# Unequal token split in the last down projection and final norm, with their scratch tiles moved to existing rings

A Trainium2 kernel in Tile, reviewed for correctness before it was run.

## The reference

~~~python
import jax, jax.numpy as jnp
from jax import lax
import numpy as np
D_MODEL = 1024
BATCH = 1
SEQ = 512
DEPTH = 2
N_META = 16
CHUNK = 64
EPS = 1e-6
HG_HEADS = 4
HG_DIM = 128
HG_WIDTH = HG_HEADS * HG_DIM
RET_HEADS = 4
RET_DK = 32
RET_DV = 64
RET_QK_WIDTH = RET_HEADS * RET_DK
RET_V_WIDTH = RET_HEADS * RET_DV
ROPE_BASE = 10000.0
LRU_WIDTH = 256
LRU_BLOCKS = 4
LRU_BLOCK = LRU_WIDTH // LRU_BLOCKS
LRU_CONV = 4
LRU_C = 8.0
D_MIX = HG_WIDTH + RET_V_WIDTH + LRU_WIDTH
IN_SIZES = (HG_WIDTH, HG_WIDTH, HG_WIDTH, HG_WIDTH,
            RET_QK_WIDTH, RET_QK_WIDTH, RET_V_WIDTH, RET_V_WIDTH,
            LRU_WIDTH, LRU_WIDTH)
IN_COLS = sum(IN_SIZES)
IN_SPLITS = tuple(int(s) for s in np.cumsum(IN_SIZES)[:-1])
D_FF = 2816
FFN_CONV = 3
kernel_name = "hymba_hgrn2_retention_rglru_convffn"
def rmsnorm(x, g):
    xf = x.astype(jnp.float32)
    y = xf * lax.rsqrt(jnp.mean(xf * xf, axis=-1, keepdims=True) + EPS)
    return (y * g.astype(jnp.float32)).astype(x.dtype)
def head_groupnorm(o, g):
    of = o.astype(jnp.float32)
    mu = jnp.mean(of, axis=-1, keepdims=True)
    var = jnp.mean(jnp.square(of - mu), axis=-1, keepdims=True)
    return ((of - mu) * lax.rsqrt(var + EPS) * g.astype(jnp.float32)).astype(o.dtype)
def causal_dwconv(x, w, b):
    width, ch = w.shape
    y = lax.conv_general_dilated(
        x, w[:, None, :].astype(x.dtype), window_strides=(1,), padding=[(width - 1, 0)],
        dimension_numbers=('NWC', 'WIO', 'NWC'), feature_group_count=ch)
    return y + b.astype(x.dtype)
def split_heads(a, n):
    bsz, t, _ = a.shape
    return a.reshape(bsz, t, n, -1).transpose(0, 2, 1, 3)
def merge_heads(a):
    bsz, h, t, d = a.shape
    return a.transpose(0, 2, 1, 3).reshape(bsz, t, h * d)
def to_chunks(a, pad):
    bsz, h, _, d = a.shape
    a = jnp.pad(a, ((0, 0), (0, 0), (pad, 0), (0, 0)))
    return a.reshape(bsz, h, -1, CHUNK, d).transpose(2, 0, 1, 3, 4)
def from_chunks(o, pad):
    n, bsz, h, c, d = o.shape
    return o.transpose(1, 2, 0, 3, 4).reshape(bsz, h, n * c, d)[:, :, pad:]
def hgrn2_chunked(q, k, v, log_f):
    bsz, h, t, dk = q.shape
    dv = v.shape[-1]
    pad = (-t) % CHUNK
    qc, kc, vc, gc = (to_chunks(a, pad) for a in (q, k, v, log_f))
    causal = jnp.tril(jnp.ones((CHUNK, CHUNK), dtype=bool))[:, :, None]
    def step(state, inp):
        qi, ki, vi, gi = inp
        b = jnp.cumsum(gi.astype(jnp.float32), axis=-2)
        diff = b[:, :, :, None, :] - b[:, :, None, :, :]
        decay = jnp.exp(jnp.where(causal, diff, -jnp.inf))
        scores = jnp.einsum('bhtd,bhtsd,bhsd->bhts', qi, decay, ki)
        o = jnp.einsum('bhts,bhse->bhte', scores, vi) + \
            jnp.einsum('bhtd,bhde->bhte', qi * jnp.exp(b), state)
        b_last = b[:, :, -1:, :]
        state = jnp.exp(b_last[:, :, 0, :])[..., None] * state + \
            jnp.einsum('bhsd,bhse->bhde', ki * jnp.exp(b_last - b), vi)
        return state, o
    s0 = jnp.zeros((bsz, h, dk, dv), jnp.float32)
    _, o = lax.scan(step, s0, (qc, kc, vc, gc))
    return from_chunks(o, pad)
def retention_chunked(q, k, v, log_gamma):
    bsz, h, t, dk = q.shape
    dv = v.shape[-1]
    pad = (-t) % CHUNK
    qc, kc, vc = (to_chunks(a, pad).transpose(1, 2, 0, 3, 4) for a in (q, k, v))
    idx = jnp.arange(CHUNK, dtype=jnp.float32)
    lg = log_gamma[:, None]
    rel = idx[:, None] - idx[None, :]
    dmat = jnp.where(rel >= 0, jnp.exp(lg[:, :, None] * jnp.maximum(rel, 0.0)), 0.0)
    scores = jnp.einsum('bhntd,bhnsd->bhnts', qc, kc) * dmat[None, :, None]
    intra = jnp.einsum('bhnts,bhnse->bhnte', scores, vc)
    w_state = jnp.exp(lg * (CHUNK - 1 - idx))
    kv = jnp.einsum('bhnsd,bhnse->nbhde', kc * w_state[None, :, None, :, None], vc)
    chunk_decay = jnp.exp(log_gamma * CHUNK)[None, :, None, None]
    def step(state, kv_n):
        return chunk_decay * state + kv_n, state
    _, r_prev = lax.scan(step, jnp.zeros((bsz, h, dk, dv), jnp.float32), kv)
    w_q = jnp.exp(lg * (idx + 1.0))
    inter = jnp.einsum('bhntd,nbhde->bhnte', qc * w_q[None, :, None, :, None], r_prev)
    o = (intra + inter).transpose(2, 0, 1, 3, 4)
    return from_chunks(o, pad)
def rope(x, cos, sin):
    x1, x2 = jnp.split(x, 2, axis=-1)
    return jnp.concatenate([x1 * cos - x2 * sin, x1 * sin + x2 * cos], axis=-1)
def rg_lru(x, gate_a_w, gate_a_b, gate_i_w, gate_i_b, lam):
    bsz, t, w = x.shape
    xb = x.reshape(bsz, t, LRU_BLOCKS, LRU_BLOCK)
    r = jax.nn.sigmoid(jnp.einsum('btnd,nde->btne', xb, gate_a_w).reshape(bsz, t, w) + gate_a_b)
    i = jax.nn.sigmoid(jnp.einsum('btnd,nde->btne', xb, gate_i_w).reshape(bsz, t, w) + gate_i_b)
    log_a = -LRU_C * r.astype(jnp.float32) * jax.nn.softplus(-lam.astype(jnp.float32))
    a = jnp.exp(log_a)
    u = jnp.sqrt(-jnp.expm1(2.0 * log_a)) * (i * x)
    def combine(c1, c2):
        a1, b1 = c1
        a2, b2 = c2
        return a1 * a2, a2 * b1 + b2
    _, hseq = lax.associative_scan(combine, (a, u), axis=1)
    return hseq.astype(x.dtype)
def hybrid_mixer(h, w_in, lb, hg_norm_g, ret_norm_g, lru_conv_w, lru_conv_b,
                 gate_a_w, gate_a_b, gate_i_w, gate_i_b, lru_lambda, w_out, cos, sin):
    proj = jnp.einsum('btd,dc->btc', h, w_in)
    hq, hf, hi, hg, rq, rk, rv, rg, lx, ly = jnp.split(proj, IN_SPLITS, axis=-1)
    z = hf.astype(jnp.float32)
    log_f = jnp.logaddexp(jnp.log(lb), jnp.log1p(-lb) + jax.nn.log_sigmoid(z))
    k_hg = (1.0 - lb) * jax.nn.sigmoid(-z)
    q_hg = jax.nn.silu(hq) * HG_DIM ** -0.5
    o_hg = hgrn2_chunked(split_heads(q_hg, HG_HEADS), split_heads(k_hg, HG_HEADS),
                         split_heads(hi, HG_HEADS), split_heads(log_f, HG_HEADS))
    o_hg = merge_heads(rmsnorm(o_hg, hg_norm_g)) * jax.nn.silu(hg)
    log_gamma = jnp.log1p(-jnp.exp2(-5.0 - jnp.arange(RET_HEADS, dtype=jnp.float32)))
    q_r = rope(split_heads(rq, RET_HEADS), cos, sin)
    k_r = rope(split_heads(rk, RET_HEADS), cos, sin) * RET_DK ** -0.5
    o_ret = retention_chunked(q_r, k_r, split_heads(rv, RET_HEADS), log_gamma)
    o_ret = merge_heads(head_groupnorm(o_ret, ret_norm_g)) * jax.nn.silu(rg)
    xc = causal_dwconv(lx, lru_conv_w, lru_conv_b)
    o_lru = rg_lru(xc, gate_a_w, gate_a_b, gate_i_w, gate_i_b, lru_lambda) * jax.nn.gelu(ly)
    merged = jnp.concatenate([o_hg, o_ret, o_lru], axis=-1)
    return jnp.einsum('btc,cd->btd', merged, w_out)
def conv_glu_ffn(h, w_up, conv_w, conv_b, w_down):
    u = causal_dwconv(jnp.einsum('btd,df->btf', h, w_up), conv_w, conv_b)
    gate, val = jnp.split(u, 2, axis=-1)
    return jnp.einsum('btf,fd->btd', jax.nn.silu(gate) * val, w_down)
def setup_inputs(seed: int = 0) -> dict:
    key = jax.random.key(seed)
    ks = jax.random.split(key, 24)
    f32 = jnp.float32
    def nrm(k, shape, scale):
        return scale * jax.random.normal(k, shape, f32)
    a_c = jax.random.uniform(ks[10], (DEPTH, LRU_WIDTH), f32, 0.9, 0.999)
    s = a_c ** (1.0 / LRU_C)
    return {
        "x": nrm(ks[0], (BATCH, SEQ, D_MODEL), 1.0),
        "meta_tokens": nrm(ks[1], (N_META, D_MODEL), 1.0),
        "norm_mix_g": 1.0 + nrm(ks[2], (DEPTH, D_MODEL), 0.02),
        "w_in": nrm(ks[3], (DEPTH, D_MODEL, IN_COLS), D_MODEL ** -0.5),
        "hg_lb_logits": nrm(ks[4], (DEPTH, HG_WIDTH), 0.1),
        "hg_norm_g": 1.0 + nrm(ks[5], (DEPTH, HG_DIM), 0.02),
        "ret_norm_g": 1.0 + nrm(ks[6], (DEPTH, RET_DV), 0.02),
        "lru_conv_w": nrm(ks[7], (DEPTH, LRU_CONV, LRU_WIDTH), LRU_CONV ** -0.5),
        "lru_conv_b": nrm(ks[8], (DEPTH, LRU_WIDTH), 0.01),
        "lru_gate_a_w": nrm(ks[9], (DEPTH, LRU_BLOCKS, LRU_BLOCK, LRU_BLOCK), LRU_BLOCK ** -0.5),
        "lru_gate_a_b": nrm(ks[11], (DEPTH, LRU_WIDTH), 0.01),
        "lru_gate_i_w": nrm(ks[12], (DEPTH, LRU_BLOCKS, LRU_BLOCK, LRU_BLOCK), LRU_BLOCK ** -0.5),
        "lru_gate_i_b": nrm(ks[13], (DEPTH, LRU_WIDTH), 0.01),
        "lru_lambda": jnp.log(s) - jnp.log1p(-s),
        "w_out": nrm(ks[14], (DEPTH, D_MIX, D_MODEL), D_MIX ** -0.5),
        "norm_ffn_g": 1.0 + nrm(ks[15], (DEPTH, D_MODEL), 0.02),
        "ffn_w_up": nrm(ks[16], (DEPTH, D_MODEL, 2 * D_FF), D_MODEL ** -0.5),
        "ffn_conv_w": nrm(ks[17], (DEPTH, FFN_CONV, 2 * D_FF), FFN_CONV ** -0.5),
        "ffn_conv_b": nrm(ks[18], (DEPTH, 2 * D_FF), 0.01),
        "ffn_w_down": nrm(ks[19], (DEPTH, D_FF, D_MODEL), D_FF ** -0.5),
        "final_norm_g": 1.0 + nrm(ks[20], (D_MODEL,), 0.02),
    }
def reference(x, meta_tokens, norm_mix_g, w_in, hg_lb_logits, hg_norm_g, ret_norm_g,
              lru_conv_w, lru_conv_b, lru_gate_a_w, lru_gate_a_b, lru_gate_i_w, lru_gate_i_b,
              lru_lambda, w_out, norm_ffn_g, ffn_w_up, ffn_conv_w, ffn_conv_b, ffn_w_down,
              final_norm_g):
    bsz = x.shape[0]
    meta = jnp.broadcast_to(meta_tokens[None].astype(x.dtype), (bsz, N_META, x.shape[-1]))
    h = jnp.concatenate([meta, x], axis=1)
    t = h.shape[1]
    pos = jnp.arange(t, dtype=jnp.float32)
    theta = ROPE_BASE ** (-jnp.linspace(0.0, 1.0, RET_DK // 2, dtype=jnp.float32))
    ang = pos[:, None] * theta[None, :]
    cos, sin = jnp.cos(ang), jnp.sin(ang)
    lb_all = jnp.cumsum(jax.nn.softmax(hg_lb_logits.astype(jnp.float32), axis=0), axis=0)
    lb_all = lb_all - lb_all[0:1]
    for l in range(DEPTH):
        h = h + hybrid_mixer(rmsnorm(h, norm_mix_g[l]), w_in[l], lb_all[l], hg_norm_g[l],
                             ret_norm_g[l], lru_conv_w[l], lru_conv_b[l], lru_gate_a_w[l],
                             lru_gate_a_b[l], lru_gate_i_w[l], lru_gate_i_b[l], lru_lambda[l],
                             w_out[l], cos, sin).astype(h.dtype)
        h = h + conv_glu_ffn(rmsnorm(h, norm_ffn_g[l]), ffn_w_up[l], ffn_conv_w[l],
                             ffn_conv_b[l], ffn_w_down[l]).astype(h.dtype)
    return rmsnorm(h, final_norm_g)[:, N_META:]
_drawn_inputs = setup_inputs
def setup_inputs(seed=0):
    import zlib
    import numpy as np
    out = dict(_drawn_inputs(seed))
    spreads = {}
    factors = {'hg_lb_logits': 8.0,
     'hg_norm_g': 4.603,
     'ret_norm_g': 6.436,
     'lru_gate_a_b': 64.0,
     'lru_gate_i_b': 64.0,
     'norm_ffn_g': 2.734,
     'ffn_conv_b': 5.629,
     'final_norm_g': 8.699,
     'lru_conv_b': 5.655}
    for name, (base, spread) in spreads.items():
        noise = np.random.default_rng([zlib.crc32(name.encode()), seed]).standard_normal(out[name].shape)
        drawn = base * np.exp(spread * noise) if base else spread * noise
        out[name] = __import__('jax').numpy.asarray(drawn.astype(out[name].dtype))
    for name, factor in factors.items():
        out[name] = (out[name] * factor).astype(out[name].dtype)
    return out
~~~

## The kernel before

This version passed the check below.

Parts that the change does not touch are left out, as marked.

~~~python
import math
from contextlib import ExitStack, nullcontext
import numpy as np
import concourse.bass as bass
import concourse.tile as tile
from concourse import mybir
from concourse._compat import with_exitstack
F32 = mybir.dt.float32
F32R = mybir.dt.float32r
I32 = mybir.dt.int32
AF = mybir.ActivationFunctionType
ALU = mybir.AluOpType
AX = mybir.AxisListType
PSUM = bass.MemoryType.PSUM
P = 128
D = 1024
KD = D // P
SEQ = 512
META = 16
T = SEQ + META
TP = 560
CH = 112
NCH = 5
DEPTH = 2
HH = 4
EPS = 1e-6
NIN = 26
NFF = 22
GROUPS = ((0, 4), (4, 8), (8, 12), (12, 16), (16, 22))
SUMS = {1: (0, 1, 2, 3)}
FAST = range(4, 22)
DOWNS = ((), (2, 2, 2, 2), (2, 2, 2, 2), (2, 2, 2, 2), (2, 2, 1, 1, 1, 1))
TM = 7
Q0 = 12
MAXH = 2
TB = 10
HN = 264
LRU_WAIT = 15.8
NORM_WAIT = 4.36
URGENT = {'h': 400, 'r': 400, 'n': 400, 'f': 400}
RET_WAIT = 0.2
LEVEL_WAIT = 2.8
W_BT = 1.13
W_ST = 2.46
W_PV = 1.8
W_QX = 0.88
W_VC = 0.97
W_KT = 1.04
W_NH = 4.74
W_RN = 6.55
W_DIA = 1.58
W_VT = 0.11
H_WAIT = 1.21
B_WAIT = 6.31
ORDER = 'x0 h0 h2 x1 h1 r y0 y1 h3 g0 s0 s1 g1 g2 g3'
ORDER1 = 'x0 h0 h2 x1 h1 r y0 y1 h3 g0 s0 s1 g1 g2 g3'
W_NB = 0.9
W_NA = 2.8
N0_WAIT = 1.3
NWARM = 13
NWARM2 = 4
NWARM3 = 4
CON_WAIT = 14.0
JOINT = 2
RW = CH + CH // 2
K_M1, K_M2, K_M4A, K_M4B, K_M8, K_M16A, K_M16B, NMK = 0, 56, 112, 168, 224, 280, 328, 376
HALVES = ((0, 264), (264, 264))
M_HQ, M_HF, M_HI, M_HG, M_RQ, M_RK, M_RV, M_RG, M_LX, M_LY = 0, 4, 8, 12, 16, 17, 18, 20, 22, 24
C_GMIX, C_GFFN, C_GFIN = 0, 8, 16
C_HGG, C_RETG = 24, 25
C_CW, C_CB, C_BA, C_BI = 26, 34, 36, 38
C_FW = 40
C_FB = C_FW + 3 * 2 * NFF
NPAR = C_FB + 2 * NFF
X_B11, X_B21, X_B22, X_T1, X_T2, X_T3, X_T4 = range(7)
C_LAM, C_LB = 0, 2 * DEPTH
NPRE = C_LB + 4 * DEPTH
K_ID, K_CEN, K_DIAG, K_CAUS, K_KVM, K_HEAD, K_G112 = 0, 128, 256, 368, 480, 736, 740
NKON = 742
@with_exitstack
def hybrid_trunk_kernel(ctx, tc, x, w_in, w_out, w_up, w_down, par, pre_in, lru_w, kon, msk, rope, out):
    nc = tc.nc
    V, S, G, PE = nc.vector, nc.scalar, nc.gpsimd, nc.tensor
    const = ctx.enter_context(tc.tile_pool(name="const", bufs=1))
    wpool = ctx.enter_context(tc.tile_pool(name="wpool", bufs=4))
    tpool = ctx.enter_context(tc.tile_pool(name="tpool", bufs=1))
    ps_mm = ctx.enter_context(tc.tile_pool(name="ps_mm", bufs=4, space=PSUM))
    ps_mx = ctx.enter_context(tc.tile_pool(name="ps_mx", bufs=4, space=PSUM))
    uid = [0]
    def nm(s):
        uid[0] += 1
        return f"{s}_{uid[0]}"
    def big(tag="t", bufs=None, shape=(P, TP), dt=F32):
        if tag == "t":
            return own(tag, n_t[0], shape, dt)
        return tpool.tile(list(shape), dt, tag=tag, name=nm(tag), bufs=bufs)
    n_t = [TB]
    phase = [None]
    def own(tag, bufs, shape, dt=F32):
        return phase[0].tile(list(shape), dt, tag=tag, name=nm(tag), bufs=bufs)
    def half(tag="hs", bufs=4):
        return tpool.tile([P, 264], F32, tag=tag, name=nm(tag), bufs=bufs)
    clk = [0.0]
    live = []
    queued = []
    done = set()
    def mm(o, a, b, start=True, stop=True, **kw):
        PE.matmul(o, a, b, start=start, stop=stop, **kw)
        n = 1
        for d in b.shape[1:]:
            n *= d
        clk[0] += (n / 2400 + 0.003) if b.dtype == F32R else (4 * max(n, 64) / 2400 + 0.006)
    def tr(o, a, n=P):
        PE.transpose(o, a, ident[0:n, 0:n])
        clk[0] += 0.22
    def launch(key, gen, wait):
        queued.append([gen, clk[0] + wait, key])
    def tick():
        heads = sum(1 for m in live if m[2][0] == "h")
        for m in list(queued):
            if m[2][0] == "h":
                if heads >= MAXH:
                    continue
                heads += 1
            queued.remove(m)
            live.append(m)
        for m in list(live):
            if clk[0] >= m[1]:
                try:
                    with tc.high_priority(URGENT[m[2][0]]) if m[2][0] in URGENT else nullcontext():
                        d = next(m[0])
                    m[1] = d + clk[0]
                except StopIteration:
                    live.remove(m)
                    done.add(m[2])
    def finish(key):
        while key not in done:
            clk[0] += 0.3
            tick()
    def mx():
        return ps_mx.tile([P, 512], F32, tag="mx", name=nm("mx"))
    hT = const.tile([P, KD, T], F32, tag="hT", name="hT")
    xh = const.tile([P, KD, T], F32R, tag="xh", name="xh")
    xl = const.tile([P, KD, T], F32R, tag="xl", name="xl")
    kc = const.tile([P, NKON], F32, tag="kc", name="kc")
    mk = const.tile([P, NMK], I32, tag="mk", name="mk")
    pr = [const.tile([P, NPAR], F32, tag=f"pr{l}", name=f"pr{l}") for l in range(DEPTH)]
    gw = [const.tile([P, 4, P], F32, tag=f"gw{l}", name=f"gw{l}") for l in range(DEPTH)]
    pre = const.tile([P, NPRE], F32, tag="pre", name="pre")
    mean0 = const.tile([P, 1], F32, tag="mean0", name="mean0")
    ones = const.tile([P, P], F32, tag="ones", name="ones")
    eps = const.tile([P, 1], F32, tag="eps", name="eps")
    one = const.tile([P, 1], F32, tag="one", name="one")
    neg = const.tile([P, 1], F32, tag="neg", name="neg")
    lbt = const.tile([P, 3, HH], F32, tag="lbt", name="lbt")
    lru_c = [const.tile([P, 2], F32, tag=f"lc{l}", name=f"lc{l}") for l in range(DEPTH)]
# ... lines 157 to 173 left out
    for l in range(DEPTH):
# ... lines 175 to 178 left out
        for g, (k0, k1) in enumerate(GROUPS):
            rows = iter(range(KD))
            for i, j in enumerate(range(k0, k1)):
                down = [next(rows) for _ in range(DOWNS[g][i] if g else 0)]
                if j in FAST:
# ... lines 184 to 186 left out
                    for q, m in enumerate(down):
                        plain(w_down[l, m, :, slice(*GROUPS[g - 1]), :], 4, "rd")
                        if q == 0:
                            items.append(("c", ri, KD))
# ... lines 191 to 200 left out
    def fetch(upto):
        while n_raw[0] <= min(upto, len(raw_src) - 1):
            i = n_raw[0]
            src, kn, ring = raw_src[i]
            if ring == "raw":
                r = wpool.tile([P, KD * P], F32, tag="raw", name=nm("raw"), bufs=3)
            else:
                r = own("rd", 2, (P, 4 * P))
            nc.sync.dma_start(r[:, 0:kn * P].rearrange("p (k c) -> p k c", c=P), src)
            raws[i] = (r, kn)
            n_raw[0] += 1
    def wtiles():
        return (wpool.tile([P, KD * P], F32R, tag="wh", name=nm("wh")),
                wpool.tile([P, KD * P], F32R, tag="wl", name=nm("wl")))
    def cut_in_two(src, n, c=None, by_dma=False):
        wh, wl = wtiles()
        h, l_, = wh[:, 0:n], wl[:, 0:n]
# ... lines 218 to 221 left out
    def prep(upto):
        while n_prep[0] <= min(upto, len(items) - 1):
# ... lines 224 to 235 left out
            else:
# ... lines 237 to 243 left out
                else:
                    s = own("ss", 2, (P, 4 * HN))
                    p0, p1 = (s[:, o * hn:(o + 1) * hn].rearrange("p (a c) -> p a c", c=P) for o in range(2))
                    if kind == "b":
# ... lines 248 to 255 left out
            n_prep[0] += 1
    def product(w, xs, t0, n, ks, ps, first, last):
        wh, wl = w
        for a, k in enumerate(ks):
            hi, lo = xs[k](t0, n)
            c = slice(k * P, (k + 1) * P)
            mm(ps[:, 0:n], wh[:, c], hi, start=(first and a == 0), stop=False)
            mm(ps[:, 0:n], wh[:, c], lo, start=False, stop=False)
            mm(ps[:, 0:n], wl[:, c], hi, start=False, stop=(last and a == len(ks) - 1))
            if a % 2 == 1:
                tick()
    def run_units(todo, xs, halves, ks=None, first=0, last=0, between=None, late=0, joint=0):
# ... lines 268 to 271 left out
        while i < n:
            if i == 0 and first:
                b = min(first, n)
            elif last and i == n - last:
                b = last
            else:
                b = 1
            blocks.append(range(i, i + b))
            i += b
        for blk in blocks:
            ws = {}
            for hi_, (t0, cn) in enumerate(halves):
                split_k = late if (late and blk[0] == 0 and hi_ == 0) else 0
                held = {}
                if joint and blk[0] == 0:
                    t0, cn = halves[hi_]
                    for u in blk[:joint]:
                        if u not in ws:
                            ws[u] = take()
                        held[u] = ps_mm.tile([P, 512], F32, tag="mm", name=nm("mm"))
# ... lines 292 to 295 left out
                    for u in held:
                        todo[u][1](hi_, t0, cn, held[u])
                for u in blk:
                    if u in held:
# ... lines 300 to 302 left out
                    if len(todo[u]) > 3:
                        t0, cn = todo[u][3][hi_]
                    ps = ps_mm.tile([P, 512], F32, tag="mm", name=nm("mm"))
                    if split_k:
                        held[u] = ps
                        product(ws[u], xs, t0, cn, ks[:-split_k], ps, True, False)
                        continue
                    product(ws[u], xs, t0, cn, ks, ps, True, True)
                    if todo[u][0] is not None:
                        finish(todo[u][0])
                    todo[u][1](hi_, t0, cn, ps)
                for u in held if split_k else ():
                    product(ws[u], xs, t0, cn, ks[-split_k:], held[u], False, True)
                    todo[u][1](hi_, t0, cn, held[u])
                if len(blk) > 1 and between is not None:
                    between(blk, hi_)
            for u in blk:
                if todo[u][2] is not None:
# ... lines 321 to 326 left out
    def pair_products(xs, kp, n, evac, between):
        def q(v, x, ps, first):
            for a in range(kp):
                hi, lo = xs(a, x)
                mm(ps[:, 0:n], v[0](a), hi, start=(first and a == 0), stop=False, skip_group_check=True)
                mm(ps[:, 0:n], v[0](a), lo, start=False, stop=False, skip_group_check=True)
                mm(ps[:, 0:n], v[1](a), hi, start=False, stop=(a == kp - 1), skip_group_check=True)
                tick()
        def part(w, o):
# ... lines 336 to 338 left out
        ba, bb, bc = mx(), *(ps_mm.tile([P, 512], F32, tag="mm", name=nm("mm")) for _ in range(2))
# ... lines 340 to 346 left out
        evac("q5", bb)
        q(part(w, kp), X_T2, ba, False)
        evac("u", ba)
        between(0)
        w = take()
        q(part(w, 0), X_B22, bb, False)
        evac("c12", bb)
        q(part(w, kp), X_T3, ba, False)
        evac("v", ba)
        between(1)
        q(part(take(), 0), X_T4, ba, False)
        evac("c21", ba)
    def split(src, hi, lo, by_dma=False):
        S.copy(hi, src)
        if by_dma:
# ... lines 362 to 365 left out
    accs = {}
    def norm_sq(k, t0, n, apart=False):
        if k == 0 or apart and k == KD - 1:
            a = half("acc", 3) if k == 0 else half("hs")
            accs.setdefault(t0, []).append(a)
            S.activation(a[:, 0:n], hT[:, k, t0:t0 + n], AF.Square)
# ... lines 372 to 381 left out
    def rstd(terms, n):
# ... lines 383 to 385 left out
        for a, t in enumerate(terms):
            for i in range(m):
                mm(ps[0:w, 8 * i + a:8 * i + a + 1], t[:, i * w:(i + 1) * w], mean0[:, 0:1])
        ss, sd, rs = (big("sm", 9, (P, 20)) for _ in range(3))
        V.tensor_reduce(ss[0:w, 0:m], ps[0:w, 0:8 * m].rearrange("p (i a) -> p i a", a=8)[:, :, 0:len(terms)],
                        axis=AX.X, op=ALU.add)
        S.activation(sd[0:w, 0:m], ss[0:w, 0:m], AF.Sqrt, bias=eps[0:w], scale=1.0)
        V.reciprocal(rs[0:w, 0:m], sd[0:w, 0:m])
        dg = half("dg", 1)
# ... lines 395 to 408 left out
    def norm_emit(l, col, t0, n, k, rs):
# ... lines 410 to 412 left out
        split(y[:, 0:n], xh[:, k, t0:t0 + n], xl[:, k, t0:t0 + n])
    def norm_split(l, col, t0, n):
        yield from norm_rest(t0, n, lambda k, rs: norm_emit(l, col, t0, n, k, rs))
    def norm_later(key, f, *a):
        launch(key, f(*a), NORM_WAIT if key[2] and key[0] == 'n' else N0_WAIT)
    def whole(hi, lo):
# ... lines 419 to 432 left out
    def hgrn_tiles(q0):
        d = {k: big() for k in ("P", "B", "A", "vT")}
        d["Q"] = own("rr", 3, (P, NCH, RW))
        G.memset(d["P"][:, T:TP], 1.0)
        G.memset(d["Q"][:, NCH - 1, T - (NCH - 1) * CH:CH], 0.0)
# ... lines 438 to 461 left out
    def hgrn(l, h, d, on):
        Pf, B, rr, A, vT = d["P"], d["B"], d["Q"], d["A"], d["vT"]
        a3 = A[:, :].rearrange("p (c t) -> p c t", t=CH)
        b3 = B[:, :].rearrange("p (c t) -> p c t", t=CH)
        sc = own("sc", 2, (CH, NCH, CH))
        vc = own("vc", 2, (CH, NCH, P))
        bt = own("bt", 1, (CH, NCH - 1, P))
        Tb = own("tb", 2, (P, 560))
        p3 = Pf[:, :].rearrange("p (c t) -> p c t", t=CH)
        t2, t4, t8, t16, t32, t64, tot = (
# ... lines 472 to 494 left out
        yield W_DIA
        ss = scores(RW)
        grow(b3, 56, 1, p3, 0)
        grow(a3, 56, 1, p3, 1)
        mul(t2, decays(p3, 56, 0), decays(p3, 56, 1))
        for cs, k, s_ in ss:
            mul(sc[:, cs, :], s_[:, :, 0:CH], m_diag.unsqueeze(1).to_broadcast([CH, k, CH]))
            put(cs, k, s_[:, :, CH:RW], 56, 1, K_M1)
        rr = own("rr", 3, (P, NCH, RW))
        S.copy(rr[:, :, 0:56].rearrange("p c (n h) -> p c n h", h=2), blocks(a3, 28, 2, 1))
        grow(a3, 28, 2, t2, 1)
# ... lines 506 to 518 left out
        yield LEVEL_WAIT
        ss = scores(168)
        grow(b3, 28, 2, t2, 0)
        grow(b3, 14, 4, t4, 0)
        grow(a3, 14, 4, t4, 1)
        mul(t8, decays(t4, 14, 0), decays(t4, 14, 1))
        for cs, k, s_ in ss:
            put(cs, k, s_[:, :, 0:56], 28, 2, K_M2)
            put(cs, k, s_[:, :, 56:112], 14, 4, K_M4A)
            put(cs, k, s_[:, :, 112:168], 14, 4, K_M4B)
        rr = own("rr", 3, (P, NCH, RW))
        S.copy(rr[:, :, 0:56].rearrange("p c (n h) -> p c n h", h=8), blocks(a3, 7, 8, 1))
        grow(a3, 7, 8, t8, 1)
# ... lines 532 to 536 left out
        yield LEVEL_WAIT
        ss = scores(152)
        grow(b3, 7, 8, t8, 0)
        grow(b3, 3, 16, t16, 0)
        grow(a3, 3, 16, t16, 1)
        mul(t32[:, :, 0:3], decays(t16, 3, 0), decays(t16, 3, 1))
        V.tensor_copy(t32[:, :, 3], t16[:, :, 6])
        for cs, k, s_ in ss:
            put(cs, k, s_[:, :, 0:56], 7, 8, K_M8)
            put(cs, k, s_[:, :, 56:104], 3, 16, K_M16A)
            put(cs, k, s_[:, :, 104:152], 3, 16, K_M16B)
        def part(x, lo, hi, t, i):
            mul(x[:, :, lo:hi], x[:, :, lo:hi], t[:, :, i:i + 1].to_broadcast([P, NCH, hi - lo]))
        rr = own("rr", 3, (P, NCH, RW))
        S.copy(rr[:, :, 0:32], a3[:, :, 32:64])
        S.copy(rr[:, :, 32:48], a3[:, :, 96:CH])
# ... lines 553 to 557 left out
        yield LEVEL_WAIT
        ss = scores(144)
        part(b3, 0, 32, t32, 1)
        part(b3, 64, 96, t32, 3)
        part(b3, 0, 64, t64, 1)
        part(a3, 64, CH, t64, 0)
        mul(tot, t64[:, :, 0:1], t64[:, :, 1:2])
        for cs, k, s_ in ss:
            for r0, w0, c0, n in ((0, 0, 32, 32), (64, 32, 96, 16), (0, 48, 64, 48), (32, 96, 64, 48)):
                S.copy(sc[r0:r0 + 32, cs, c0:c0 + n], s_[r0:r0 + 32, :, w0:w0 + n])
# ... lines 568 to 574 left out
        for c in range(NCH - 1):
            mm(pk[:, c * P:(c + 1) * P], bt[:, c, :], vc[:, c, :])
        st = own("st", 2, (P, NCH - 1, P))
        V.tensor_copy(st[:, 0, :], pk[:, 0:P])
        for c in range(1, NCH - 1):
            V.scalar_tensor_tensor(st[:, c, :], st[:, c - 1, :], tot[:, c, :], pk[:, c * P:(c + 1) * P],
                                   op0=ALU.mult, op1=ALU.add)
        yield W_ST
        parts = [(mx(), big("t", TB, (CH, 4, P)), 0, 4), (mx(), own("u", 1, (CH, 1, P)), 4, 1)]
        ss, sd, rs = (big("sm", 9, (P, 20))[0:CH] for _ in range(3))
        for o, sq, c0, k in parts:
            for c in range(k):
                mm(o[0:CH, c * P:(c + 1) * P], sc[:, c0 + c, :], vc[:, c0 + c, :], start=True, stop=(c0 + c == 0))
                if c0 + c > 0:
                    mm(o[0:CH, c * P:(c + 1) * P], A[:, (c0 + c) * CH:(c0 + c + 1) * CH], st[:, c0 + c - 1, :],
                       start=False, stop=True)
            S.activation(sq, o[0:CH, 0:k * P].rearrange("p (c e) -> p c e", e=P), AF.Square)
            V.tensor_reduce(ss[:, c0:c0 + k], sq, axis=AX.X, op=ALU.add)
        S.activation(sd[:, 0:NCH], ss[:, 0:NCH], AF.Sqrt, bias=eps[0:CH], scale=1.0 / P)
        V.reciprocal(rs[:, 0:NCH], sd[:, 0:NCH])
        for o, sq, c0, k in parts:
# ... lines 596 to 605 left out
    def retention(l, kr, qr, vT, on):
        kq = []
        for j, r in ((0, kr), (1, qr)):
            cs_, sn_ = big(), big()
            nc.scalar.dma_start(cs_[:, 0:T], rope[:, 2 * j, :])
            nc.scalar.dma_start(sn_[:, 0:T], rope[:, 2 * j + 1, :])
            sw = big()
            V.stream_shuffle(sw[:, 0:T], r[:, 0:T], mask=swap)
            V.tensor_tensor(sw[:, 0:T], sw[:, 0:T], sn_[:, 0:T], op=ALU.mult)
# ... lines 615 to 619 left out
        for v in vT:
            G.memset(v[:, T:TP], 0.0)
        vc = [own("vc", 2, (CH, NCH, P)) for _ in range(2)]
        for c in range(NCH):
            pv = mx()
# ... lines 625 to 628 left out
            yield W_VC
        ktt = own("bt", 1, (CH, NCH - 1, P))
        pk = mx()
        for c in range(NCH - 1):
# ... lines 633 to 635 left out
        osb = []
        ss = big("sm", 9, (P, 20))[0:CH]
        R = None
        for c in range(NCH):
            cs = slice(c * CH, (c + 1) * CH)
            qx = big()[:, 0:HH * CH].rearrange("p (h t) -> p h t", t=CH)
            V.tensor_tensor(qx, qt[:, cs].unsqueeze(1).to_broadcast([P, HH, CH]),
                            m_head.unsqueeze(2).to_broadcast([P, HH, CH]), op=ALU.mult)
            yield W_QX
            p = mx()
            mm(p[0:CH, 0:HH * CH], kt[:, cs], qx.rearrange("p h t -> p (h t)"))
            sc = big()[0:CH, 0:HH * CH].rearrange("p (h t) -> p h t", t=CH)
            V.tensor_tensor(sc, p[0:CH, 0:HH * CH].rearrange("p (h t) -> p h t", t=CH),
                            m_caus.unsqueeze(1).to_broadcast([CH, HH, CH]), op=ALU.mult)
            yield W_PV
            if c % 2 == 0:
                po = mx()
                osb.append(big())
            at = (c % 2) * 256
            if R is not None:
                mm(po[0:CH, at:at + 256], qt[:, cs], R, start=True, stop=False)
            for hd in range(HH):
                mm(po[0:CH, at + hd * 64:at + hd * 64 + 64], sc[:, hd, :], vc[hd // 2][:, c, hd % 2 * 64:hd % 2 * 64 + 64],
                   start=(R is None), stop=(R is None or hd == HH - 1))
            if c < NCH - 1:
                pkv = mx()
                for j in range(2):
                    mm(pkv[:, j * P:(j + 1) * P], ktt[:, c, :], vc[j][:, c, :])
                Rn = own("st", 2, (P, 512))[:, 0:256]
                V.tensor_tensor(Rn, pkv[:, 0:256], m_kv, op=ALU.mult)
                if R is not None:
                    V.scalar_tensor_tensor(Rn, R, g112, Rn, op0=ALU.mult, op1=ALU.add)
                R = Rn
            if c % 2 == 1 or c == NCH - 1:
                n = at + 256
                S.copy(osb[-1][0:CH, 0:n], po[0:CH, 0:n])
                sq = big()
                S.activation(sq[0:CH, 0:n], po[0:CH, 0:n], AF.Square)
                V.tensor_reduce(ss[:, 8 * (c // 2):8 * (c // 2) + n // 64],
                                sq[0:CH, 0:n].rearrange("p (g e) -> p g e", e=64), axis=AX.X, op=ALU.add)
        sd, rs = (big("sm", 9, (P, 20))[0:CH] for _ in range(2))
        S.activation(sd, ss, AF.Sqrt, bias=eps[0:CH], scale=1.0 / 64)
        V.reciprocal(rs, sd)
        for i in range(3):
# ... lines 680 to 694 left out
    def lru_prep(l):
        lam = pre[:, C_LAM + 2 * l:C_LAM + 2 * l + 2]
        tt = const.tile([P, 5, 2], F32, tag=f"lp{l}", name=f"lp{l}")
# ... lines 698 to 713 left out
    def lb_prep():
        a0, a1 = pre[:, C_LB:C_LB + 4], pre[:, C_LB + 4:C_LB + 8]
        tt = const.tile([P, 4, 4], F32, tag="lbp", name="lbp")
# ... lines 717 to 730 left out
    def lru(l, j, xp, on):
        p = pr[l]
        xc = big()
        cw = C_CW + 4 * j
        S.activation(xc[:, 0:T], xp[:, 3:3 + T], AF.Identity, bias=p[:, C_CB + j:C_CB + j + 1],
                     scale=p[:, cw + 3:cw + 4])
        for i in (2, 1, 0):
            V.scalar_tensor_tensor(xc[:, 0:T], xp[:, i:i + T], p[:, cw + i:cw + i + 1], xc[:, 0:T],
                                   op0=ALU.mult, op1=ALU.add)
        r, ig = big(), big()
        yield LRU_WAIT
        for (t0, n) in HALVES:
            for (dst, wi, bc) in ((r, 0, C_BA), (ig, 1, C_BI)):
                ps = mx()
                mm(ps[:, 0:n], gw[l][:, 2 * wi + j, :], xc[:, t0:t0 + n])
                S.activation(dst[:, t0:t0 + n], ps[:, 0:n], AF.Sigmoid, bias=p[:, bc + j:bc + j + 1], scale=1.0)
            yield 0.5
        th, rd = big(), big()
        S.activation(th[:, 0:T], r[:, 0:T], AF.Tanh, scale=lru_c[l][:, j:j + 1])
        V.tensor_tensor(ig[:, 0:T], ig[:, 0:T], xc[:, 0:T], op=ALU.mult)
        S.activation(r[:, 0:T], th[:, 0:T], AF.Identity, bias=one, scale=1.0)
        for (t0, n) in HALVES:
            V.reciprocal(rd[:, t0:t0 + n], r[:, t0:t0 + n])
        S.activation(th[:, 0:T], th[:, 0:T], AF.Sqrt)
        V.scalar_tensor_tensor(th[:, 0:T], th[:, 0:T], 2.0, rd[:, 0:T], op0=ALU.mult, op1=ALU.mult)
        V.tensor_tensor(th[:, 0:T], th[:, 0:T], ig[:, 0:T], op=ALU.mult)
        S.activation(rd[:, 0:T], rd[:, 0:T], AF.Identity, bias=neg, scale=2.0)
        V.tensor_tensor_scan(on[:, 0:T], rd[:, 0:T], th[:, 0:T], 0.0, op0=ALU.mult, op1=ALU.add)
    def silu_gate(on, hi, lo):
        def f(i, t0, n, ps):
# ... lines 761 to 780 left out
    def layer(l):
        lastl = l == DEPTH - 1
        phase[0], n_t[0] = tc.alloc_tile_pool(name=f"mixers{l}", bufs=1), TB
        mg = [None] * KD
        plan = {}
        ons = [None] * KD
        def get_on(k):
            if ons[k] is None:
                ons[k] = own("on", 4, (P, T))
            return ons[k]
        def gate_evac(kind, k):
            def f(i, t0, n, ps):
                if mg[k] is None:
                    mg[k] = (own("ah", KD, (P, T), F32R), own("al", KD, (P, T), F32R))
                kind(get_on(k), *mg[k])(i, t0, n, ps)
            return f
        for h in range(HH):
            box = {}
            def lazy(j, h=h, box=box):
                def f(i, t0, n, ps):
                    if not box:
                        box["d"] = hgrn_tiles(Q0 if lastl else 0)
                        box["f"] = hgrn_evac(l, h, box["d"])
                    box["f"][j](i, t0, n, ps)
# ... lines 805 to 813 left out
        def keep(key, pad=0, z=0):
            def f(i, t0, n, ps):
                if key not in rb:
                    rb[key] = big()
                    if pad:
                        G.memset(rb[key][:, 0:pad], 0.0)
# ... lines 820 to 828 left out
        def lfin(j):
            def g():
                yield from lru(l, j, rb[f"x{j}"], get_on(6 + j))
            launch(("l", l, j), g(), 0.6)
        plan[M_RK], plan[M_RQ] = (None, keep("k"), None), (None, keep("q", z=Q0 if lastl else 0), None)
        plan[M_RV], plan[M_RV + 1] = (None, keep("v0"), None), (None, keep("v1"), rfin)
        for j in range(2):
            plan[M_LX + j] = (None, keep(f"x{j}", 3), lambda j=j: lfin(j))
            plan[M_RG + j] = (("r", l), gate_evac(silu_gate, 4 + j), None)
            plan[M_LY + j] = (("l", l, j), gate_evac(gelu_gate, 6 + j), None)
        hv = ((Q0, 258), (Q0 + 258, 258)) if lastl else HALVES
        for m in (M_RQ, M_RG, M_RG + 1, M_LY, M_LY + 1, *range(M_HQ + 1, M_HQ + HH), *range(M_HG, M_HG + HH)):
            plan[m] = (*plan[m], hv)
        run_units([plan[m] for m in orders[l]], xs_norm, HALVES, first=4, joint=0 if l else JOINT)
        def resid_sq(m):
            def f(i, t0, n, ps):
# ... lines 845 to 847 left out
            return f
        def norm_next(blk, hi_):
            if KD - 1 in blk:
                norm_later(("n", l, hi_), norm_split, l, C_GFFN, *hv[hi_])
        run_units([(None, resid_sq(m), None) for m in range(KD)], [whole(*a) for a in mg], hv, ks=[0, 1, 2, 6, 7, 4, 5, 3],
                  first=4, last=4, between=norm_next)
        phase[0].release()
        phase[0], n_t[0] = tc.alloc_tile_pool(name=f"mlp{l}", bufs=1), TM
        c0 = META if lastl else 0
        cn = T - c0
        hd = ((META, 256), (272, 256)) if lastl else HALVES
        act = {}
        def conv(u, c, m):
# ... lines 861 to 867 left out
        def new_u():
            u, c = big(), big()
            if c0 == 0:
                G.memset(u[:, 0:2], 0.0)
# ... lines 872 to 876 left out
        def value(j, us):
            u, c = us["v"]
            conv(u, c, NFF + j)
            V.tensor_tensor(c[:, 0:cn], c[:, 0:cn], us["g"][1][:, 0:cn], op=ALU.mult)
            act[j] = own("ah", 8, (P, T), F32R), own("al", 8, (P, T), F32R)
            split(c[:, 0:cn], *(x[:, c0:T] for x in act[j]))
        def up_pair(j):
# ... lines 884 to 894 left out
        (h0, hn), (h1, _) = hv
        tsum = own("th", 1, (P, KD // 2, 4, HN), F32R), own("tl", 1, (P, KD // 2, 4, HN), F32R)
        def sum_pair(a):
            st_ = own("ss", 2, (P, 4 * HN))[:, 0:4 * hn].rearrange("p (i t) -> p i t", t=hn)
            t1, t2, t3, t4 = (st_[:, i] for i in range(4))
            (h11, l11), (h12, l12), (h21, l21), (h22, l22) = (
# ... lines 901 to 915 left out
        def up_fast(j, halves):
# ... lines 917 to 923 left out
                    S.copy(ug[:, hn:2 * hn], p)
                elif what == "q5":
                    S.activation(uv[:, hn:2 * hn], p, AF.Copy, scale=-1.0)
                elif what == "c11b":
                    V.tensor_tensor(ug[:, 0:hn], ug[:, 0:hn], p, op=ALU.add)
                elif what == "c12":
                    V.tensor_tensor(ug[:, hn:2 * hn], ug[:, hn:2 * hn], p, op=ALU.add)
                    u, c = us["g"]
                    tap(u, c, j, c0, T, u[:, 2 + c0:2 + T])
                    gate(j, us)
                elif what == "v":
                    V.tensor_tensor(uv[:, hn:2 * hn], uv[:, hn:2 * hn], p, op=ALU.subtract)
                else:
                    S.activation(uv[:, 0:hn], p, AF.Copy, scale=-1.0)
                    u, c = us["v"]
                    tap(u, c, NFF + j, c0, T, u[:, 2 + c0:2 + T])
                    value(j, us)
            cut_at = (len(halves) + 1) // 2
            def between(i):
                for f in (halves[:cut_at], halves[cut_at:])[i]:
                    f()
            pair_products(xs_fast, KD // 2, hn, evac, between)
        def down_halves(m, xs):
            w = []
            def f(t0, n):
                if not w:
                    w.append(take())
                ps = ps_mm.tile([P, 512], F32, tag="mm", name=nm("mm"))
                product(w[0], xs, t0, n, range(len(xs)), ps, True, True)
                resid(m)(0, t0, n, ps)
            return [lambda t0=t0, n=n: f(t0, n) for t0, n in hd]
        for g, (k0, k1) in enumerate(GROUPS):
            rows = iter(range(KD))
            prev = [whole(*act[k]) for k in range(*GROUPS[g - 1])] if g else []
            for i, j in enumerate(range(k0, k1)):
                halves = [f for _ in range(DOWNS[g][i] if g else 0) for f in down_halves(next(rows), prev)]
                if j in FAST:
                    up_fast(j, halves)
                else:
                    if j == 0:
                        run_units([u for i_ in range(2) for u in up_pair(i_)], xs_norm, hv, first=4)
                    elif j > 1:
                        run_units(up_pair(j), xs_norm, hv)
                    if j in SUMS:
                        for a in SUMS[j]:
                            sum_pair(a)
        def final(t0, n):
            ys = {}
            def emit(k, rs):
                if k % 2 == 0:
                    ys[0] = big("t", TB, (P, 2, 256))
                y = ys[0]
                V.scalar_tensor_tensor(y[:, k % 2, 0:n], hT[:, k, t0:t0 + n], pr[l][:, C_GFIN + k:C_GFIN + k + 1],
                                       rs, op0=ALU.mult, op1=ALU.mult)
                if k % 2 == 1:
                    nc.sync.dma_start(out[(k - 1) * P:(k + 1) * P, t0 - META:t0 - META + n]
                                      .rearrange("(j p) t -> p j t", p=P), y[:, :, 0:n])
            yield from norm_rest(t0, n, emit)
        def norm_after(blk, hi_):
            if KD - 1 not in blk:
                return
            if lastl:
                norm_later(("f", l, hi_), final, *hd[hi_])
            else:
                norm_later(("n", l + 1, hi_), norm_split, l + 1, C_GMIX, *hd[hi_])
        run_units([(None, resid_sq(m), None) for m in range(KD)], [whole(*act[k]) for k in range(*GROUPS[-1])],
                  hd, first=4, late=1, last=4, between=norm_after)
        if lastl:
            finish(("f", l, 1))
        phase[0].release()
    with tc.manual_schedule(engines={mybir.EngineType.PE, mybir.EngineType.SP}):
        V.memset(eps, EPS)
        V.memset(one, 1.0)
        G.memset(mean0, 1.0 / D)
        G.memset(ones, 1.0)
        V.memset(neg, -1.0)
        S.activation(big("sm", 9, (P, 20))[:, 0:1], one, AF.Sqrt)
        (a0, an), (b0, bn) = HALVES
        for k in (0, 4):
            nc.sync.dma_start(hT[:, k:k + 4, a0:a0 + an], x[:, k:k + 4, a0:a0 + an])
        fetch(0)
        nc.sync.dma_start(kc[:, 0:P], kon[:, 0:P])
        nc.sync.dma_start(pr[0], par[0])
        nc.sync.dma_start(hT[:, 0:4, b0:b0 + bn], x[:, 0:4, b0:b0 + bn])
        fetch(1)
        nc.sync.dma_start(hT[:, 4:8, b0:b0 + bn], x[:, 4:8, b0:b0 + bn])
        fetch(2)
        nc.sync.dma_start(kc[:, P:], kon[:, P:])
        warm(NWARM)
        ws = []
        def cut(i):
            fetch(i)
            r, kn = raws.pop(i)
            wh, wl = ready[i] = wtiles()
            n_prep[0] = i + 1
            ws.append((r, wh, wl))
        def hi(i, k0, k1):
            r, wh, wl = ws[i]
            S.copy(wh[:, k0 * P:k1 * P], r[:, k0 * P:k1 * P])
        def lo(i, k0, k1):
            r, wh, wl = ws[i]
            V.tensor_tensor(wl[:, k0 * P:k1 * P], r[:, k0 * P:k1 * P], wh[:, k0 * P:k1 * P].bitcast(F32),
                            op=ALU.subtract)
        def sq_s(k):
            t = half("acc", 3)
            S.activation(t[:, 0:an], hT[:, k, a0:a0 + an], AF.Square)
            return t
        def sq_v(k):
            t = half("hs")
            V.tensor_tensor(t[:, 0:an], hT[:, k, a0:a0 + an], hT[:, k, a0:a0 + an], op=ALU.mult)
            return t
        def add(a, b):
            V.tensor_tensor(a[:, 0:an], a[:, 0:an], b[:, 0:an], op=ALU.add)
        ya, bs = {}, {}
        def bsq(*ks):
            for k in ks:
                bs[k] = half("acc", 3)
                S.activation(bs[k][:, 0:bn], hT[:, k, b0:b0 + bn], AF.Square)
        def badd(*ks):
            for k in ks:
                V.tensor_tensor(bs[0][:, 0:bn], bs[0][:, 0:bn], bs[k][:, 0:bn], op=ALU.add)
        def scale(k):
            ya[k] = half("hs")
            V.scalar_tensor_tensor(ya[k][:, 0:an], hT[:, k, a0:a0 + an], pr[0][:, C_GMIX + k:C_GMIX + k + 1], rs,
                                   op0=ALU.mult, op1=ALU.mult)
            S.copy(xh[:, k, a0:a0 + an], ya[k][:, 0:an])
# ... lines 1050 to 1094 left out
        def second_half():
            yield B_WAIT
            yield from norm_split(0, C_GMIX, b0, bn)
        def rest():
            yield CON_WAIT
# ... lines 1100 to 1112 left out
def _tables():
# ... lines 1114 to 1120 left out
    lg = np.log1p(-np.exp2(-5.0 - np.arange(4)))
    hd = np.arange(P) // 32
    g112 = np.exp(lg * CH)
    kon[:, K_KVM:K_KVM + 256] = (hd[:, None] == (np.arange(256) // 64)[None, :]) * g112[hd][:, None]
    kon[:, K_HEAD:K_HEAD + 4] = hd[:, None] == np.arange(4)[None, :]
    kon[:, K_G112] = g112[hd]
    msk = np.zeros((P, NMK), np.int32)
    t1, si = np.arange(CH), np.arange(CH)[:, None]
# ... lines 1129 to 1143 left out
    loc = np.arange(T) % CH
    up = np.exp(lg[hd][:, None] * loc[None, :])
    dn = np.exp(-lg[hd][:, None] * loc[None, :]) * 32 ** -0.5
    rope = np.stack([c * dn, sg * dn, c * up, sg * up], axis=1)
    return kon.astype(np.float32), msk, rope.astype(np.float32)
def _layout(a):
# ... lines 1150 to 1164 left out
    for l in range(DEPTH):
        p = par[l]
        p[:, C_GMIX:C_GMIX + 8] = col(f["norm_mix_g"][l])
        p[:, C_GFFN:C_GFFN + 8] = col(f["norm_ffn_g"][l])
        p[:, C_GFIN:C_GFIN + 8] = col(f["final_norm_g"])
# ... lines 1170 to 1188 left out
_INS = ["x", "w_in", "w_out", "w_up", "w_down", "par", "pre", "lru_w", "kon", "msk", "rope"]
def kernel(**inputs):
    import concourse.bacc as _bacc
    from concourse.bass_utils import run_bass_kernel_spmd as _run
    nc = _bacc.Bacc("TRN2", target_bir_lowering=False, num_devices=1)
    laid = _layout(inputs)
    arrays, args = {}, []
    for name in _INS:
        a = np.ascontiguousarray(laid[name])
        arrays[f"in_{name}_dram"] = a
        args.append(nc.dram_tensor(f"in_{name}_dram", a.shape, mybir.dt.from_np(a.dtype), kind="ExternalInput").ap())
    args.append(nc.dram_tensor("out_0_dram", (D, SEQ), F32, kind="ExternalOutput").ap())
# ... lines 1201 to 1206 left out
~~~

## The change

The last layer's closing down projection is cut into 324 and 188 token columns instead of 256 and 256. More of the final norm then runs under the matmuls of the second part, and the tail after the last matmul is shorter. The old 264-column scratch tiles are too narrow for 324 columns, so in this phase `half` hands out tiles of the mixer/MLP phase pool (`rd` for the sums of squares, `t` for the rest). The output staging pair moves to the `ss` ring, so no SBUF is added.

~~~diff
--- before.py
+++ after.py
@@ -94,12 +94,15 @@
         if tag == "t":
             return own(tag, n_t[0], shape, dt)
         return tpool.tile(list(shape), dt, tag=tag, name=nm(tag), bufs=bufs)
     n_t = [TB]
+    wide = [False]
     phase = [None]
     def own(tag, bufs, shape, dt=F32):
         return phase[0].tile(list(shape), dt, tag=tag, name=nm(tag), bufs=bufs)
     def half(tag="hs", bufs=4):
+        if wide[0]:
+            return own("rd", 2, (P, 4 * P)) if tag == "acc" else big()
         return tpool.tile([P, 264], F32, tag=tag, name=nm(tag), bufs=bufs)
     clk = [0.0]
     live = []
     queued = []
@@ -970,25 +973,27 @@
         def final(t0, n):
             ys = {}
             def emit(k, rs):
                 if k % 2 == 0:
-                    ys[0] = big("t", TB, (P, 2, 256))
+                    ys[0] = own("ss", 2, (P, 4 * HN))[:, 0:2 * n].rearrange("p (j t) -> p j t", t=n)
                 y = ys[0]
                 V.scalar_tensor_tensor(y[:, k % 2, 0:n], hT[:, k, t0:t0 + n], pr[l][:, C_GFIN + k:C_GFIN + k + 1],
                                        rs, op0=ALU.mult, op1=ALU.mult)
                 if k % 2 == 1:
                     nc.sync.dma_start(out[(k - 1) * P:(k + 1) * P, t0 - META:t0 - META + n]
                                       .rearrange("(j p) t -> p j t", p=P), y[:, :, 0:n])
             yield from norm_rest(t0, n, emit)
+        ends = ((META, 324), (META + 324, 188)) if lastl else HALVES
+        wide[0] = lastl
         def norm_after(blk, hi_):
             if KD - 1 not in blk:
                 return
             if lastl:
-                norm_later(("f", l, hi_), final, *hd[hi_])
+                norm_later(("f", l, hi_), final, *ends[hi_])
             else:
-                norm_later(("n", l + 1, hi_), norm_split, l + 1, C_GMIX, *hd[hi_])
+                norm_later(("n", l + 1, hi_), norm_split, l + 1, C_GMIX, *ends[hi_])
         run_units([(None, resid_sq(m), None) for m in range(KD)], [whole(*act[k]) for k in range(*GROUPS[-1])],
-                  hd, first=4, late=1, last=4, between=norm_after)
+                  ends, first=4, late=1, last=4, between=norm_after)
         if lastl:
             finish(("f", l, 1))
         phase[0].release()
     with tc.manual_schedule(engines={mybir.EngineType.PE, mybir.EngineType.SP}):
~~~

## The check

The check is the build for the chip, then a run in the instruction-level simulator with its race detector on. The run must end, and the outputs must be finite and agree with the reference within bounds. The ways it can end:

A. it passes
B. a data race: two accesses to the same memory (SBUF, PSUM or DRAM) that nothing orders, a PSUM bank conflict among them
C. a semaphore race: a wait that different increments can meet, or an increment or clear that is not ordered with a wait and can change what the wait sees
D. deadlock or hang: instructions wait on each other for ever, whether the build finds the cycle, the simulator stops, or the run times out
E. NaN or inf turns up in an output or on the way
F. wrong values: finite, but they differ from the reference by more than the check allows
G. a read of memory that was never written or still holds another tile's data, or an access out of bounds
H. the build refuses the kernel: no space, an operand or instruction that the hardware rules do not allow, or a check of the builder such as low-precision accumulation
I. the chip stops the program with an error

## The review, before the run

**Column cover.** `ends` is (16, 324), (340, 188): columns 16 to 340 and 340 to 528. That is exactly META to T, with no gap or overlap. `act[j]` is written over `c0:T`, which is 16 to 528, so `product` reads only written columns. The output columns are 0 to 324 and 324 to 512. Layer 0 gets `HALVES`, the same value as its `hd`.

**Older split still in use.** `down_halves` keeps `hd` = (16, 256), (272, 256) for earlier groups. Its residual writes to `hT` cross the new cut at 340. These are Tile tiles, so the overlap is ordered by tracked dependences and not by equal slices. Final half 0 reads `hT` 16 to 340 while half 1's residual writes 340 to 528, which is disjoint.

**Widths.** The accumulator is `own("rd", 2, (P, 4 * P))`, 512 columns against 324. Squares and `dg` come from `big()`, 560 columns. The output pair needs 2·324 = 648 of the 4·264 = 1056 columns of `ss`. A matmul output of 324 fp32 fits one 512-column PSUM bank. Every shape matches its tag's existing shape, so the pool does not grow.

**`rd` ring, 2 slots.** `norm_sq` asks for an `acc` only at `k == 0`, once per half, so two tiles exist. The other `rd` users are 4-block weight loads. The closing weights are 6 blocks (`GROUPS[-1]` is 16 to 22), too wide for `rd`, so no later load competes. By the first `acc`, earlier raws have been consumed in code order.

**`t` ring, 7 slots.** The ring now holds short-lived squares, possibly one separate last square per half, and `dg`. A square written after `dg` in code order must wait for `dg`, which waits for PE's statistics matmuls. Squares do not hold PSUM, and evacuation is the residual add, so the projection matmuls do not depend on them in return; PE's statistics matmuls do, but those that `dg` needs come earlier on PE. No cycle follows. The u/c tiles of chunk 21 are finished by then.

**`ss` ring, 2 slots.** Each `final` generator holds at most one pair not yet sent: allocation at even `k`, DMA at odd `k`. With two generators interleaved, any allocation finds at most one other pair not yet sent in program order. SP's fixed order places the needed store before the reuse, and Tile makes the slot wait for that store. Weight and `sum_pair` uses of `ss` are over.

**`wide` flag.** It is set after the group loop, just before the last `run_units`. The layer's FFN-norm generators, which use 264-wide tiles, ended long before. In layer 0 it stays False.

**`accs` keys.** The last layer uses 12 and 270 for the FFN norm and now 16 and 340 for the final norm. There is no collision.

**Finishing.** Only `finish(("f", l, 1))` is awaited. Half 0 is launched four units earlier: 4 × 18 matmuls × (188/2400 + 0.003) ≈ 5.9 on the code's clock. It has the same visible structure and stands earlier in `live`, so it should finish first.

**PSUM.** `late=1` holds four `mm` banks as before, and `ps_mm` has four. The flag order is unchanged. fp32r operands start at even columns and have even lengths.

**Numerics.** The arithmetic per token is unchanged up to the order in which the squares are added; otherwise only the grouping of columns moves.

**Least trust: `rstd`,** whose choice of `m` and `w` is not shown. The matmuls cover `m*w` columns, so `m*w` must equal n with w ≤ 128. If `m` is the ceiling of n/128, then 324 = 3·108 and 188 = 2·94. The older sizes fit the same rule: 264 = 3·88, 258 = 3·86, 256 = 2·128. A rule fixed to three pieces for every size but 256 would leave two of 188 columns uncovered. A broadcast placed at a large offset in the statistics bank could also overflow at 324. Neither is suggested by the visible lines, and both new sizes divide cleanly under the natural rule.

Chances: A 0.91, B 0.01, C 0.005, D 0.025, E 0.01, F 0.01, G 0.015, H 0.01, I 0.005.

Forecast: A

## The result

The version passed the check. It also gave the right result on a Trainium2 chip.

## An earlier try

An earlier version of this change was refused by the build:

~~~text
ValueError: Not enough space for pool "mixers0" with 93.21875 kb per partition, max_allocated=0 in MemoryType.SB. There was 92.1875 kb per partition left
  Pool allocated at kernel.py:783
  line 1203, in kernel: hybrid_trunk_kernel(tc, *args)
~~~

From that version to this one:

~~~diff
--- before.py
+++ after.py
@@ -89,23 +89,26 @@
     uid = [0]
     def nm(s):
         uid[0] += 1
         return f"{s}_{uid[0]}"
     def big(tag="t", bufs=None, shape=(P, TP), dt=F32):
         if tag == "t":
             return own(tag, n_t[0], shape, dt)
         return tpool.tile(list(shape), dt, tag=tag, name=nm(tag), bufs=bufs)
     n_t = [TB]
+    wide = [False]
     phase = [None]
     def own(tag, bufs, shape, dt=F32):
         return phase[0].tile(list(shape), dt, tag=tag, name=nm(tag), bufs=bufs)
     def half(tag="hs", bufs=4):
-        return tpool.tile([P, 324], F32, tag=tag, name=nm(tag), bufs=bufs)
+        if wide[0]:
+            return own("rd", 2, (P, 4 * P)) if tag == "acc" else big()
+        return tpool.tile([P, 264], F32, tag=tag, name=nm(tag), bufs=bufs)
     clk = [0.0]
     live = []
     queued = []
     done = set()
     def mm(o, a, b, start=True, stop=True, **kw):
         PE.matmul(o, a, b, start=start, stop=stop, **kw)
         n = 1
         for d in b.shape[1:]:
             n *= d
@@ -974,18 +977,19 @@
                     ys[0] = own("ss", 2, (P, 4 * HN))[:, 0:2 * n].rearrange("p (j t) -> p j t", t=n)
                 y = ys[0]
                 V.scalar_tensor_tensor(y[:, k % 2, 0:n], hT[:, k, t0:t0 + n], pr[l][:, C_GFIN + k:C_GFIN + k + 1],
                                        rs, op0=ALU.mult, op1=ALU.mult)
                 if k % 2 == 1:
                     nc.sync.dma_start(out[(k - 1) * P:(k + 1) * P, t0 - META:t0 - META + n]
                                       .rearrange("(j p) t -> p j t", p=P), y[:, :, 0:n])
             yield from norm_rest(t0, n, emit)
         ends = ((META, 324), (META + 324, 188)) if lastl else HALVES
+        wide[0] = lastl
         def norm_after(blk, hi_):
             if KD - 1 not in blk:
                 return
             if lastl:
                 norm_later(("f", l, hi_), final, *ends[hi_])
             else:
                 norm_later(("n", l + 1, hi_), norm_split, l + 1, C_GMIX, *ends[hi_])
         run_units([(None, resid_sq(m), None) for m in range(KD)], [whole(*act[k]) for k in range(*GROUPS[-1])],
                   ends, first=4, late=1, last=4, between=norm_after)
~~~

## Which parts matter

Each of these was run through the same check:

- the change without its part at lines 102 to 102 (from `return tpool.tile([P, 264], F32, tag=tag, name=nm(tag), bufs=bufs)`) of the kernel before: was refused by the build ("IndexError: slice (Some(0), Some(324), None) for dimension 1 is out of range [0, 264] for [128, 264] /   line 992, in layer: run_units([(None, resid_sq(m), None) for m in range(KD)], [whole(*act[k]) for k in range(*GROUPS[-1])], /   line 317, in run_units: todo[u][1](hi_, t0, cn, held[u])")
- the change without its part at lines 974 to 974 (from `ys[0] = big("t", TB, (P, 2, 256))`) of the kernel before: was refused by the build ("IndexError: slice (Some(0), Some(324), None) for dimension 2 is out of range [0, 256] for [128, 2, 256] /   line 134, in tick: d = next(m[0]) /   line 984, in final: yield from norm_rest(t0, n, emit)")

## Why

**Scratch width.** The last down projection now evacuates 324 columns, and the old `half` tile has 264. The wide branch returns `own("rd", 2, (P, 4 * P))`, 512 columns, for the accumulator and `big()`, 560 columns, for the rest. A run decides this. Without the edit near `half`, the build stops with "slice (Some(0), Some(324), None) for dimension 1 is out of range [0, 264] for [128, 264]".

**SBUF space.** Widening `half` in place was the earlier try. Those tiles come from `tpool`, which lives for the whole kernel. The visible tags `hs` (4), `acc` (3) and `dg` (1) make 8 tiles. Each grows by 60 fp32 columns, 240 bytes, so they take 1.875 KiB before padding.

That build stopped at "mixers0", which wanted 93.21875 kb with 92.1875 kb left, a shortage of 1.03125 kb. The cost fell on a layer-0 pool that never uses the wide split. The final version asks for tags of the phase pool at the shapes they already have, so no pool grows.

**Output pair.** Two rows of 324 columns need 648. The `ss` tile has 4·264 = 1056. Without this part the build stops with "out of range [0, 256] for [128, 2, 256]". Enlarging the `t` tile to 648 columns would have grown every `t` slot past its 560 columns; not run.

**`rd` sharing.** Its two slots serve one accumulator per half. The other visible use is a four-block weight load. The closing weights have six blocks, 768 columns, which cannot fit a 512-column `rd` tile, so they cannot compete for the slots.

**`ss` sharing.** A pair is taken at even `k` and stored by `nc.sync.dma_start` at odd `k`. Each of the two generators therefore has at most one unsent pair, against two slots. The tracked release makes the next writer wait for the earlier store.

**Column cover and overlap.** Columns 16 to 340 and 340 to 528 meet exactly. Earlier groups still update `hT` by `hd`, cut at 272. The crossing slices are ordered by tracked accesses to one tile, and the race detector reported nothing.

**Flag timing.** `wide[0] = lastl` runs after the group loop, so layer 0 and all earlier norms keep the 264-column tiles. Set at the top of the last layer, it would have sent mixer-phase scratch to `rd` and `t` of that pool as well; not run.

**Finishing.** Only `finish(("f", l, 1))` is awaited. Half 0 is ahead because it is launched earlier and stands earlier in `live`. On the kernel's clock the gap shrinks from about 7.9 (256 columns) to about 5.9 (188 columns) for 72 matmuls. A half 0 still live at the end would lose its stores. The matching output shows that it completed.

**Statistics.** `rstd` uses `m` pieces of width `w`, chosen on a line left out. Correct values over all columns show that 324 and 188 are handled, but not by which rule.

**Not settled.** The runs decide the sizes. No run varies slot counts, launch order or the flag's place, so the ordering arguments rest on the visible code and on the pass. Any gain in time is not shown.

## On a chip

The result states that this version also gave the right values on a Trainium2 chip, so the values of that run are not an open question. The Trainium skill's "PSUM — Partial Sum Buffer" says data and written-bits persist between kernels on a core within one runtime process. How often the chip run was repeated is not shown.

## The review in hindsight

The forecast was right. The deciding step was the width count: "Every shape matches its tag's existing shape, so the pool does not grow." The earlier try and both left-out runs confirm that size and space were binding limits here.

The place named as least trusted, `rstd`, could not be closed from the visible lines. The review said so and tested the plausible rule on old and new sizes: 324 = 3·108 and 188 = 2·94. The correct result agrees, though it does not prove that rule.

Two points are looser than they read. "fp32r operands start at even columns and have even lengths" is offered as a safety point without a stated rule that requires it. The finishing argument gives the new gap of 5.9 but not the old one of about 7.9, so it does not show that the change narrows this margin.

## What to carry to other kernels

When a split becomes unequal, follow the larger part into every scratch and staging tile it reaches; here two tiles sized for older splits each stopped the build when left unchanged. Before widening a tile in place, multiply the added bytes by the slots of every tag it serves, and ask which pools live at the same time. Here about 2 KiB added for the last layer left a layer-0 pool about 1 kb short. Borrowing a ring of the current phase costs no space if the shape already fits and the slot count stays the same, but count its other users and its slots again.
